# A change to a kernel

A Trainium2 kernel in raw Bass. Each change is traced through the code before it is run; then its result is given, and at the end why.

## The inputs

From the reference program:

~~~python
D_MODEL = 2048
BATCH = 1
SEQ = 128
DEPTH = 2
DEC_BATCH = 1
DEC_SEQ = 256
PAST_LEN = 128
GRID_W = 64
HEAD_DIM = 64
ATTN_W = D_MODEL // 2
N_HEADS = ATTN_W // HEAD_DIM
N_KV_HEADS = 4
GQA_GROUP = N_HEADS // N_KV_HEADS
KV_W = N_KV_HEADS * HEAD_DIM
POOL_W = D_MODEL // 4
POOL_WINDOWS = (2, 4, 8, 16)
POOL_GROUPS = len(POOL_WINDOWS)
POOL_GW = POOL_W // POOL_GROUPS
CONV_W = D_MODEL // 4
CONV_K = 31
MIX_W = ATTN_W + POOL_W + CONV_W
IN_W = ATTN_W + 2 * KV_W + POOL_W + 2 * CONV_W
WINDOW = 128
BLOCK = 128
D_FF = 4 * D_MODEL
ROPE_BASE = 10000.0
EPS = 1e-6
NEG = -1e30
kernel_name = 'hybrid_pool_swa_conformer_flow_step'
_drawn_inputs = setup_inputs
def setup_inputs(seed: int = 0) -> dict:
    key = jax.random.key(seed)
    ks = jax.random.split(key, 24)
    def nrm(k, shape, scale):
        return jax.random.normal(k, shape, jnp.float32) * scale
    return {
        'x_prompt': nrm(ks[0], (BATCH, SEQ, D_MODEL), 1.0),
        'x_sample': nrm(ks[1], (DEC_BATCH, DEC_SEQ, D_MODEL), 1.0),
        'cache_k': nrm(ks[2], (DEC_BATCH, DEPTH, PAST_LEN, N_KV_HEADS, HEAD_DIM), 1.0),
        'cache_v': nrm(ks[3], (DEC_BATCH, DEPTH, PAST_LEN, N_KV_HEADS, HEAD_DIM), 1.0),
        'c': nrm(ks[4], (DEC_BATCH, D_MODEL), 1.0),
        'c_ctx': nrm(ks[5], (D_MODEL,), 1.0),
        'w_ada': nrm(ks[6], (DEPTH, D_MODEL, 6 * D_MODEL), D_MODEL ** -0.5),
        'b_ada': nrm(ks[7], (DEPTH, 6 * D_MODEL), 0.02),
        'g_pre1': 1.0 + nrm(ks[8], (DEPTH, D_MODEL), 0.02),
        'g_post1': 1.0 + nrm(ks[9], (DEPTH, D_MODEL), 0.02),
        'g_pre2': 1.0 + nrm(ks[10], (DEPTH, D_MODEL), 0.02),
        'g_post2': 1.0 + nrm(ks[11], (DEPTH, D_MODEL), 0.02),
        'w_in': nrm(ks[12], (DEPTH, D_MODEL, IN_W), D_MODEL ** -0.5),
        'sink': nrm(ks[13], (DEPTH, N_HEADS), 0.5),
        'w_pool': nrm(ks[14], (DEPTH, POOL_GROUPS, POOL_GW, POOL_GW), POOL_GW ** -0.5),
        'pool_scale': 1.0 + nrm(ks[15], (DEPTH, POOL_W), 0.1),
        'conv_dw': nrm(ks[16], (DEPTH, CONV_K, CONV_W), CONV_K ** -0.5),
        'conv_b': nrm(ks[17], (DEPTH, CONV_W), 0.02),
        'conv_ln_g': 1.0 + nrm(ks[18], (DEPTH, CONV_W), 0.02),
        'conv_ln_b': nrm(ks[19], (DEPTH, CONV_W), 0.02),
        'w_conv_pw': nrm(ks[20], (DEPTH, CONV_W, CONV_W), CONV_W ** -0.5),
        'w_out': nrm(ks[21], (DEPTH, MIX_W, D_MODEL), MIX_W ** -0.5),
        'w_mlp1': nrm(ks[22], (DEPTH, D_MODEL, D_FF), D_MODEL ** -0.5),
        'w_mlp2': nrm(ks[23], (DEPTH, D_FF, D_MODEL), D_FF ** -0.5),
    }
def setup_inputs(seed=0):
    import zlib
    import numpy as np
    out = dict(_drawn_inputs(seed))
    spreads = {}
    factors = {'g_pre1': 2.946,
     'g_post1': 4.326,
     'g_pre2': 4.622,
     'g_post2': 4.843,
     'sink': 64.0,
     'conv_b': 7.116,
     'conv_ln_g': 8.0,
     'conv_ln_b': 8.0,
     'cache_k': 8.0,
     'cache_v': 8.0}
    for name, (base, spread) in spreads.items():
        noise = np.random.default_rng([zlib.crc32(name.encode()), seed]).standard_normal(out[name].shape)
        drawn = base * np.exp(spread * noise) if base else spread * noise
        out[name] = __import__('jax').numpy.asarray(drawn.astype(out[name].dtype))
    for name, factor in factors.items():
        out[name] = (out[name] * factor).astype(out[name].dtype)
    return out
~~~

## The kernel

This version passes the check below. Parts that the changes do not touch are left out, as marked.

~~~python
from contextlib import ExitStack
import concourse.bass as bass
from concourse import mybir
F32 = mybir.dt.float32
F32R = mybir.dt.float32r
ALU = mybir.AluOpType
ACT = mybir.ActivationFunctionType
AX_X = mybir.AxisListType.X
P = 128
D = 2048
DEPTH = 2
CTX, LAT = 128, 256
TOK = CTX + LAT
GROUPS = ((0, 0, CTX), (1, CTX, TOK))
DT = D // P
HD = 64
HEADS, KV_HEADS = 16, 4
IN_W = 3072
D_FF = 4 * D
# ... lines 20 to 22 left out
SCALE = HD ** -0.5
Q0, K0, V0, PU0, CA0, CG0 = 0, 8, 10, 12, 16, 20
SLOTS = 4
UC = 256
CHUNK = 8
CHUNKS = D_FF // P // CHUNK
Q_IN, Q_OUT, Q_MLP = 0, 12, 20
Q_CHUNK = 8
Q_LAYER = Q_MLP + CHUNKS * Q_CHUNK
B_IN, B_OUT, B_MLP = 0, 12, 28
B_CHUNK = 12
B_LAYER = B_MLP + CHUNKS * B_CHUNK
# ... lines 35 to 40 stand in the diff
CONV_OUT = CONV_LAT + LAT
P_HALF = max(POOL_WINDOWS) // 2
POOL_PAD = P_HALF + CTX + 2 * P_HALF + LAT + P_HALF
POOL_LAT = P_HALF + CTX + 2 * P_HALF
BANK_SUM, BANK_VAR, BANK_ADA, BANK_MOD = 4, 5, 6, 7
# ... lines 46 to 49 left out
class Chain:
    def __init__(self, engine, sem):
        self.engine, self.sem, self.n = engine, sem, 0
    def mark(self, instruction):
        instruction.then_inc(self.sem, 1)
        self.n = self.n + 1
        return self.n
    def wait(self, mark):
        self.engine.wait_ge(self.sem, mark)
    def link(self, instruction):
        self.wait(self.mark(instruction))
def backbone(nc, x_prompt, x_sample, cache_k, cache_v, c, c_ctx, w_ada, b_ada, g_pre1, g_post1, g_pre2,
# ... lines 62 to 64 left out
    with ctx:
        def sem(name):
            return ctx.enter_context(nc.semaphore(name))
        base = -(-nc.sbuf_base // 32) * 32
        arena_bytes = nc.sbuf_bytes_remaining // 32 * 32 - 32
        ctx.enter_context(nc.sbuf_tensor("arena", [P, arena_bytes // 4], F32))
        top = [0]
        def at(name, shape, dt, offset):
            return nc.alloc_sbuf_tensor_at(name, [P, *shape], dt, offset=base + offset)
        def new(name, shape, dt=F32):
            size = 4
            for n in shape:
                size *= n
            t = at(name, shape, dt, top[0])
            top[0] += -(-size // 32) * 32
            assert top[0] <= arena_bytes, (name, top[0], arena_bytes)
            return t
        x = new("x", [DT, TOK])
        h_hi = new("h_hi", [DT, TOK], F32R)
        h_lo = new("h_lo", [DT, TOK], F32R)
        z_at = top[0]
        z = new("z", [24, TOK])
        t_at = top[0]
        full = new("full", [DT, TOK])
        hid_hi = at("hid_hi", [CHUNK, TOK], F32R, t_at)
        hid_lo = at("hid_lo", [CHUNK, TOK], F32R, t_at + 4 * CHUNK * TOK)
        raw = new("raw", [SLOTS, 4, UC])
        w_hi = new("w_hi", [SLOTS, 4, UC], F32R)
        w_lo = new("w_lo", [SLOTS, 4, UC], F32R)
        ada_raw = new("ada_raw", [SLOTS, 4, UC])
        ident = new("ident", [P])
        ones = new("ones", [P])
# ... lines 97 to 109 stand in the diff
        nbias = new("nbias", [2, 2])
        sink_in = new("sink_in", [2, 2])
        sink_e = new("sink_e", [2, 2])
        row_sum = new("row_sum", [2, 2])
        rden = new("rden", [2, 2])
# ... lines 115 to 117 left out
        glu = at("glu", [4, CONV_PAD], F32, t_off(0))
        conv = at("conv", [4, CONV_OUT], F32, t_off(4 * CONV_PAD))
        act_in = at("act_in", [4, TOK], F32, t_off(0))
        rot = at("rot", [4, LAT], F32, t_off(prob_n))
        ck = at("ck", [256], F32, t_off(prob_n + 4 * LAT))
        k_out = at("k_out", [256], F32, t_off(prob_n + 4 * LAT + 256))
        cos_t = at("cos_t", [LAT], F32, t_off(2 * prob_n))
# ... lines 125 to 145 left out
        c_rows = at("c_rows", [P], F32, z_at + 4 * 19 * TOK)
        y_rows = at("y_rows", [3, D], F32, t_off(0))
        ps = ctx.enter_context(nc.psum_tensor("ps", [P, 8, 512], F32))
        def sems(names):
            return [sem(n) for n in names.split()]
        raw_landed = [sem(f"raw_landed{s}") for s in range(SLOTS)]
        ada_landed = [sem(f"ada_landed{s}") for s in range(SLOTS)]
        hi_ready, lo_ready, unit_used, acc_free = sems("hi_ready lo_ready unit_used acc_free")
        ada_used, ada_copied, ada_turned, mods_ready = sems("ada_used ada_copied ada_turned mods_ready")
        rows_landed, sinks_landed, x_landed, consts_ready = sems("rows_landed sinks_landed x_landed consts_ready")
        rows_turned, cond_raw, cond_sig, cond_ready, x_turned, x_copied = sems(
            "rows_turned cond_raw cond_sig cond_ready x_turned x_copied")
        sq_ready, sq_used, var_ready, std_ready = sems("sq_ready sq_used var_ready std_ready")
        x_updated, full_ready, h_hi_ready, h_ready = sems("x_updated full_ready h_hi_ready h_ready")
# ... lines 160 to 165 stand in the diff
            "lnv_ready lnstd_ready ln_ready silu_sig conv_act pw_ready pw_hi pw_done")
        pool_summed, pooled, pool_mm, pool_hi, pool_done = sems("pool_summed pooled pool_mm pool_hi pool_done")
        rope_landed, cachev_landed, kv_turned, v_ready, ck_turned, kd_ready, kv_out = sems(
            "rope_landed cachev_landed kv_turned v_ready ck_turned kd_ready kv_out")
        s_ready, nb_ready, p_ready, rden_ready, pn_ready, t_ready, pt_ready, o_ready, o_hi, o_done = sems(
            "s_ready nb_ready p_ready rden_ready pn_ready t_ready pt_ready o_ready o_hi o_done")
        sqh_ready, hidh_ready, hid_ready, added = sems("sqh_ready hidh_ready hid_ready added")
        y_turned, y_copied, y_stored, c_landed, c_turned = sems("y_turned y_copied y_stored c_landed c_turned")
        dve_chain, act_chain, pool_chain = sems("dve_chain act_chain pool_chain")
        def quad(layer, phase):
            return layer * Q_LAYER + phase
        def blk(layer, phase):
            return layer * B_LAYER + phase
        def per_token(t, n, lo=0, hi=TOK):
            return t[:, lo:hi].unsqueeze(1).to_broadcast([P, n, hi - lo])
        block = ctx.enter_context(nc.Block())
        @block.sync
        def _(sp):
            def load_unit(j, q, src, wait=True):
                if wait:
                    sp.wait_ge(lo_ready, 4 * q + j - 3)
                sp.dma_start(raw[:, j % 4, :, :], src).then_inc(raw_landed[j % 4], 16)
            def load_ada(layer, m, j, wait=True):
                n = layer * ADA_BLOCKS + m
                if wait:
                    sp.wait_ge(ada_used, 4 * n + j - 3)
                src = w_ada[layer, 512 * j:512 * j + 512, bass.ds(m * UC, UC)]
                sp.dma_start(ada_raw[:, j, :, :], src.rearrange("(k p) n -> p k n", p=P)).then_inc(ada_landed[j], 16)
            def part(w, layer, row, col):
                return w[layer, bass.ds(row, 512), bass.ds(col, UC)].rearrange("(k p) n -> p k n", p=P)
            def load_blocks(layer, w, q, col, ada):
                for j in range(8):
                    load_unit(j, q, part(w, layer, 512 * (j % 4), col + UC * (j // 4)))
                    if ada is not None:
                        load_ada(ada[0], ada[1] + j // 4, j % 4)
            for g, w in enumerate((c_ctx, c[0])):
                sp.dma_start(c_rows[DT * g:DT * g + DT, :], w.rearrange("(t p) -> t p", p=P)).then_inc(c_landed, 16)
            sp.dma_start(staged[:, 0, :], x_prompt[0, :, :]).then_inc(x_landed, 16)
            sp.dma_start(staged[:, 1:3, :], x_sample[0, :, :].rearrange("(b p) n -> p b n", p=P)).then_inc(x_landed, 16)
            for j in range(4):
                load_ada(0, 0, j, wait=False)
            for j in range(4):
                load_unit(j, 0, part(w_in, 0, 512 * j, CA0 * P), wait=False)
# ... lines 209 to 211 left out
            for layer in range(DEPTH):
                first = layer == 0
# ... lines 214 to 240 left out
                if first:
                    for j in range(4):
                        load_out(0, 0, j)
                    with sp.Fori(0, 3) as i:
# ... lines 245 to 248 left out
                    with sp.Fori(0, 3) as i:
                        for j in range(4):
                            load_ada(0, i + ADA_OUT, j)
                            load_out(i + 1, 1, j)
                    for j in range(4):
                        load_ada(0, ADA_OUT + 3, j)
                else:
                    for half in range(2):
                        with sp.Fori(0, 4) as i:
# ... lines 258 to 273 stand in the diff
                sp.wait_ge(y_copied, g + 1)
                sp.dma_start(outs[b][:, 512 * j:512 * j + 512], y_rows[:, b, 512 * j:512 * j + 512]).then_inc(y_stored, 16)
            sp.wait_ge(y_stored, 16 * 12)
        @block.gpsimd
        def _(pool):
            chain = Chain(pool, pool_chain)
            nc.gpsimd.memset(ones[:, :], 1.0).then_inc(consts_ready, 1)
# ... lines 281 to 296 stand in the diff
            nc.gpsimd.memset(rden[:, 1, 1:2], 0.0).then_inc(added, 1)
            def scale_rest(n, out, src, signal, first):
                pool.wait_ge(rstd_ready, n + 1)
                for i in range(first, 8):
                    nc.gpsimd.tensor_tensor(out[:, 2 * i:2 * i + 2, :], src[:, 2 * i:2 * i + 2, :], per_token(rstd, 2),
                                            ALU.mult).then_inc(signal, 1)
            def add_squares(u, i):
# ... lines 304 to 306 left out
                nc.gpsimd.tensor_tensor(z[:, 16:18, :], z[:, 16:18, :], z[:, 18:20, :], ALU.add).then_inc(psq_added, 1)
            for layer in range(DEPTH):
                scale_rest(4 * layer, full, x, x_scaled, 1)
                pool.wait_ge(h_ready, (2 * layer + 1) * 8)
                pool.dma_start(pw_w[:, :, :], w_conv_pw[layer].rearrange("(k p) n -> p k n", p=P)).then_inc(conv_w_landed, 16)
                pool.dma_start(pool_w[:, :, :], w_pool[layer].rearrange("g c d -> c g d")).then_inc(conv_w_landed, 16)
# ... lines 313 to 318 stand in the diff
                    if k == 0:
                        chain.link(nc.gpsimd.tensor_scalar(out, src, w, pa[:, layer, CONV_B + 3:CONV_B + 4], ALU.mult, ALU.add))
                    else:
                        product = (conv_p0, conv_p1)[k % 2]
                        chain.link(nc.gpsimd.tensor_scalar(product[:, :], src, w, None, ALU.mult))
                        chain.mark(nc.gpsimd.tensor_tensor(out, out, product[:, :], ALU.add))
# ... lines 325 to 329 left out
                pool.wait_ge(acc_free, blk(layer, 6))
                nc.gpsimd.tensor_copy(pool_a[:, :, P_HALF:P_HALF + CTX], z[:, PU0:PU0 + 4, 0:CTX])
                chain.link(nc.gpsimd.tensor_copy(pool_a[:, :, POOL_LAT:POOL_LAT + LAT], z[:, PU0:PU0 + 4, CTX:TOK]))
# ... lines 333 to 356 left out
                for k in range(8):
                    pool.wait_ge(acc_free, blk(layer, B_OUT + 9) + k)
                    dst = z[:, 2 * k:2 * k + 2, :]
                    part = z[:, 2 * k + 8:2 * k + 10, :] if k < 4 else mix_t[:, 2 * k - 8:2 * k - 6, :]
                    nc.gpsimd.tensor_tensor(dst, dst, part, ALU.add).then_inc(mix_added, 1)
# ... lines 362 to 367 left out
                def hidden_squares(ch):
                    with pool.Fori(0, 4) as i:
                        hidden = ch * 4 + i + layer * 32
                        pool.wait_ge(acc_free, ch * B_CHUNK + i + blk(layer, B_MLP + 1))
                        pool.wait_ge(hid_ready, hidden + 1)
                        nc.gpsimd.tensor_tensor(z[:, 18:20, :], z[:, 16:18, :], z[:, 16:18, :], ALU.mult).then_inc(sqh_ready, 1)
                with pool.Fori(0, CHUNKS - 1) as ch:
                    hidden_squares(ch)
                    with pool.Fori(0, 4) as i:
                        for e in range(2):
                            pool.wait_ge(acc_free, blk(layer, B_MLP + 5 + e) + ch * B_CHUNK + i * 2)
                            dst = z[:, bass.ds(i * 4 + 2 * e, 2), :]
                            nc.gpsimd.tensor_tensor(dst, dst, z[:, 20 + 2 * e:22 + 2 * e, :], ALU.add).then_inc(added, 1)
                hidden_squares(CHUNKS - 1)
                for k in range(8):
                    pool.wait_ge(acc_free, blk(layer, B_MLP + 5) + (CHUNKS - 1) * B_CHUNK + k)
                    dst, e = z[:, 2 * k:2 * k + 2, :], 2 * (k % 2)
                    nc.gpsimd.tensor_tensor(dst, dst, z[:, 20 + e:22 + e, :], ALU.add).then_inc(added, 1)
# ... lines 386 to 389 left out
        def _(act):
# ... lines 391 to 394 left out
            def eight_units(q, evict, prefetch=8, before=None):
                for j in range(8):
                    if before and j in before:
                        before[j]()
                    act.wait_ge(unit_used, 4 * q + (j + 1))
                    if j in evict:
                        evict[j]()
                    if j < prefetch:
                        w_high(j, q + 1)
            def copy_out(pair, tile):
                nc.scalar.activation(z[:, bass.ds(tile, 2), :], ps[:, 2 * pair:2 * pair + 2, 0:TOK], ACT.Copy).then_inc(acc_free, 1)
# ... lines 406 to 419 left out
            def root(n):
                act.wait_ge(var_ready, n + 1)
                nc.scalar.activation(rstd[:, :], rstd[:, :], ACT.Sqrt).then_inc(std_ready, 1)
            def h_high(m):
                for i in range(8):
                    act.wait_ge(full_ready, 8 * m + i + 1)
                    nc.scalar.activation(h_hi[:, 2 * i:2 * i + 2, :], full[:, 2 * i:2 * i + 2, :], ACT.Copy).then_inc(h_hi_ready, 1)
# ... lines 427 to 445 left out
            for layer in range(DEPTH):
# ... lines 447 to 454 left out
                act.wait_ge(acc_free, blk(layer, 4))
# ... lines 456 to 461 left out
                def ln_root():
                    act.wait_ge(lnv_ready, layer + 1)
                    nc.scalar.activation(rstd[:, :], rstd[:, :], ACT.Sqrt).then_inc(lnstd_ready, 1)
# ... lines 465 to 477 left out
                for t in range(4):
                    act.wait_ge(pw_ready, 4 * layer + t + 1)
                    nc.scalar.activation(h_hi[:, 12 + t, :], ps[:, t, 0:TOK], ACT.Copy).then_inc(pw_hi, 1)
# ... lines 481 to 496 left out
                def out_high(s):
                    pair, what = STEPS[s]
                    act.wait_ge(o_ready, layer * len(STEPS) + s + 1)
                    nc.scalar.activation(h_hi[:, pair, P * what:P * what + P], ps[:, BANK_MOD, 256:384], ACT.Copy).then_inc(o_hi, 1)
                def side_unit(s):
# ... lines 502 to 504 left out
                    if u % 2:
# ... lines 506 to 508 left out
                        nc.scalar.activation(dst, ps[:, 0:2, 0:TOK], ACT.Copy).then_inc(acc_free, 1)
# ... lines 510 to 537 left out
                def relu_out(pair, tile, ch, b):
                    hidden = ch * 4 + b
                    act.wait_ge(sqh_ready, hidden + (32 * layer + 1))
                    nc.scalar.activation(z[:, 16:18, :], ps[:, 2 * pair:2 * pair + 2, 0:TOK], ACT.Relu).then_inc(acc_free, 1)
                    act.wait_ge(acc_free, blk(layer, B_MLP + 1) + ch * B_CHUNK + b)
                    nc.scalar.activation(hid_hi[:, bass.ds(tile, 2), :], z[:, 16:18, :], ACT.Square).then_inc(hidh_ready, 1)
                def sum_out(pair, n):
                    act.wait_ge(added, n + 1)
                    nc.scalar.activation(z[:, 20 + 2 * pair:22 + 2 * pair, :], ps[:, 2 * pair:2 * pair + 2, 0:TOK],
                                         ACT.Copy).then_inc(acc_free, 1)
                def up(ch, q):
                    with act.Fori(0, 2) as i:
                        eight_units(q + i * 2, {3: lambda: relu_out(0, i * 4, ch, i * 2),
                                                7: lambda: relu_out(1, i * 4 + 2, ch, i * 2 + 1)})
                def down(ch, q, i, prefetch=8):
                    n = 64 * layer + ch * 8 + i * 4
                    eight_units(q + 4 + i * 2, {2 * k + 1: (lambda k=k: sum_out(k % 2, n + k)) for k in range(4)}, prefetch)
# ... lines 555 to 568 left out
                act.wait_ge(hid_ready, 32 * (layer + 1) + 1)
# ... lines 570 to 579 left out
        def _(dve):
            chain = Chain(dve, dve_chain)
            def w_low(j, q):
                dve.wait_ge(hi_ready, 4 * q + (j + 1))
                nc.vector.tensor_tensor(w_lo[:, j % 4, :, :], raw[:, j % 4, :, :], w_hi[:, j % 4, :, :].bitcast(F32),
                                        ALU.subtract).then_inc(lo_ready, 1)
            def ada_copy(n):
                dve.wait_ge(ada_used, 4 * n + 4)
                nc.vector.tensor_copy(ada_s[:, :], ps[:, BANK_ADA, 0:UC]).then_inc(ada_copied, 1)
            def ada_mods(layer, m, n):
                dve.wait_ge(ada_turned, n + 1)
                nc.vector.tensor_tensor(mods[:, layer, bass.ds(m * 2, 2), :],
                                        ps[:, BANK_MOD, 0:4].rearrange("p (t g) -> p t g", g=2),
                                        pb[:, layer, bass.ds(m * 2, 2)].unsqueeze(2).to_broadcast([P, 2, 2]),
                                        ALU.add).then_inc(mods_ready, 1)
            def eight_units(q, before=None, after=None, prefetch=8):
                for j in range(8):
                    for f in (before or {}).get(j, ()):
                        f()
                    if j < prefetch:
                        w_low(j, q + 1)
                    for f in (after or {}).get(j, ()):
                        f()
            def ada_pair(layer, m):
                n = layer * ADA_BLOCKS + m
                return ({3: [lambda: ada_copy(n)], 4: [lambda: ada_mods(layer, m, n)], 7: [lambda: ada_copy(n + 1)]},
                        {7: [lambda: ada_mods(layer, m + 1, n + 1)]})
            def inverse_root(n):
# ... lines 608 to 611 left out
                nc.vector.tensor_scalar(rstd[:, :], ps[:, BANK_SUM, 0:TOK], 1.0 / D, EPS, ALU.mult, ALU.add).then_inc(var_ready, 1)
                dve.wait_ge(std_ready, n + 1)
                nc.vector.reciprocal(rstd[:, :], rstd[:, :]).then_inc(rstd_ready, 1)
# ... lines 615 to 630 left out
            def build_h(m, layer, k, shift):
                def low(i):
                    dve.wait_ge(h_hi_ready, 8 * m + i + 1)
                    nc.vector.tensor_tensor(h_lo[:, 2 * i:2 * i + 2, :], full[:, 2 * i:2 * i + 2, :],
                                            h_hi[:, 2 * i:2 * i + 2, :].bitcast(F32), ALU.subtract).then_inc(h_ready, 1)
                mark = scaled(full, x, 0)
                for i in range(8):
# ... lines 638 to 641 left out
                    for t in (2 * i, 2 * i + 1):
                        for g, a, b in GROUPS:
                            last = nc.vector.tensor_scalar(full[:, t, a:b], full[:, t, a:b], coef[:, k, t, g:g + 1],
                                                           mods[:, layer, shift + t, g:g + 1], ALU.mult, ALU.add)
# ... lines 646 to 650 left out
                return pa[:, layer, g0:g0 + DT].unsqueeze(2).to_broadcast([P, DT, 2])
            def scale_coef(k, layer, sc, g0):
                chain.link(nc.vector.scalar_tensor_tensor(out=coef[:, k, :, :], in0=mods[:, layer, sc:sc + DT, :], scalar=1.0,
                                                          in1=gain(k, layer, g0), op0=ALU.add, op1=ALU.mult))
            def gate_coef(k, layer, g, g0):
# ... lines 656 to 662 stand in the diff
            last.then_inc(cond_ready, 1)
            dve.wait_ge(rows_turned, 1)
            for layer in range(DEPTH):
                nc.vector.tensor_copy(pa[:, layer, :], ps[:, layer, 0:ROWS_A])
                nc.vector.tensor_copy(pb[:, layer, :], ps[:, layer, 128:224])
                chain.link(nc.vector.tensor_copy(pc[:, layer, :], ps[:, layer, 256:380]))
            dve.wait_ge(sinks_landed, 16)
            chain.link(nc.vector.tensor_scalar(nsinks[:, :, :], sinks[:, :, :], -1.0, None, ALU.mult))
            for j in range(4):
                w_low(j, 0)
            for a, b in ((0, 4), (4, 8)):
                with dve.Fori(a, b) as m:
                    ada_copy(m)
                    ada_mods(0, m, m)
# ... lines 677 to 680 left out
            n0 = chain.n
            with dve.Fori(0, 8) as i:
# ... lines 683 to 685 left out
                dve.wait_ge(mods_ready, i + 9)
# ... lines 687 to 696 left out
                nc.vector.tensor_tensor(h_lo[:, bass.ds(i * 2, 2), :], full[:, bass.ds(i * 2, 2), :],
                                        h_hi[:, bass.ds(i * 2, 2), :].bitcast(F32), ALU.subtract).then_inc(h_ready, 1)
            chain.n = n0 + 8
            for layer in range(DEPTH):
                first = layer == 0
                n_mods = ADA_BLOCKS * layer
                if not first:
                    dve.wait_ge(mods_ready, 2 * ADA_BLOCKS)
# ... lines 705 to 715 left out
                n0 = chain.n
                with dve.Fori(0, 3) as i:
# ... lines 718 to 720 left out
                    def tap(k):
                        src, out = glu[:, bass.ds(i, 1), k:k + CONV_OUT], conv_odd[:, :, :] if k % 2 else done
# ... lines 723 to 734 left out
                    before, after = ada_pair(0, i * 2 + ADA_QKV) if first else ({}, {})
# ... lines 736 to 754 left out
                def variance():
                    dve.wait_ge(csq_used, layer + 1)
                    nc.vector.tensor_scalar(rstd[:, :], ps[:, BANK_VAR, 0:TOK], 1.0 / 512, EPS, ALU.mult, ALU.add).then_inc(lnv_ready, 1)
# ... lines 758 to 765 left out
                def silu():
                    dve.wait_ge(silu_sig, layer + 1)
                    nc.vector.tensor_tensor(act_in[:, :, :], act_in[:, :, :], z[:, CG0:CG0 + 4, :], ALU.mult).then_inc(conv_act, 1)
                before, after = ada_pair(0, ADA_QKV + 6) if first else ({}, {})
# ... lines 770 to 787 left out
                for g in range(4):
                    dve.wait_ge(pool_hi, 4 * layer + g + 1)
                    nc.vector.scalar_tensor_tensor(out=h_lo[:, 8 + g, :], in0=ps[:, g, 0:TOK],
                                                   scalar=pa[:, layer, POOL_S + g:POOL_S + g + 1],
                                                   in1=h_hi[:, 8 + g, :].bitcast(F32), op0=ALU.mult, op1=ALU.subtract).then_inc(pool_done, 1)
# ... lines 793 to 796 left out
                for a in range(2):
                    for b in range(2):
                        last = nc.vector.tensor_copy(kdv[64 * b:64 * b + 64, :, a, TOK:512],
                                                     ps[64 * a:64 * a + 64, BANK_MOD, 256:512].rearrange("p (t n) -> p t n", n=P))
                last.then_inc(kd_ready, 1)
# ... lines 802 to 807 stand in the diff
                    k = s % 2
                    dve.wait_ge(s_ready, done + s + 1)
                    n = TOK if what else CTX
                    if what:
                        m = ps[:, 2:4, (P if what == 1 else 0):][:, :, 0:P]
                        chain.link(nc.vector.tensor_tensor(m, m, masks[:, what - 1, :].unsqueeze(1).to_broadcast([P, 2, P]), ALU.add))
                    chain.link(nc.vector.reduce_max(row_max[:, k, :], ps[:, 2:4, 0:n], AX_X))
                    chain.link(nc.vector.scalar_tensor_tensor(out=nbias[:, k, :], in0=row_max[:, k, :], scalar=-SCALE,
                                                              in1=nsinks[:, layer, 2 * pair:2 * pair + 2], op0=ALU.mult, op1=ALU.min))
                    nc.vector.tensor_tensor(sink_in[:, k, :], nbias[:, k, :], sinks[:, layer, 2 * pair:2 * pair + 2], ALU.add).then_inc(nb_ready, 1)
                def denominator(s):
                    k = s % 2
                    dve.wait_ge(p_ready, done + s + 1)
                    chain.link(nc.vector.tensor_tensor(row_sum[:, k, :], row_sum[:, k, :], sink_e[:, k, :], ALU.add))
# ... lines 822 to 870 left out
                with dve.Fori(0, 2) as i:
                    eight_units(quad(layer, Q_OUT + 4) + i * 2, *(ada_pair(0, i * 2 + ADA_OUT) if first else ()))
                dve.wait_ge(mods_ready, n_mods + ADA_BLOCKS)
# ... lines 874 to 879 left out
                dve.wait_ge(x_updated, 8 * (2 * layer + 1))
                build_h(2 * layer + 1, layer, 2, SH2)
                def hidden_low(tile, n):
                    dve.wait_ge(hidh_ready, n + 1)
# ... lines 884 to 912 stand in the diff
        @block.tensor
        def _(pe):
            def unit(j, q, pair, kt, hi, lo, begin, end):
                pe.wait_ge(lo_ready, 4 * q + (j + 1))
                for k in range(4):
                    for t in range(2):
                        for i, (w, v) in enumerate(((w_hi, hi), (w_hi, lo), (w_lo, hi))):
                            last = nc.tensor.matmul(ps[:, 2 * pair + t, 0:TOK], w[:, j % 4, k, P * t:P * t + P], v[:, kt + k, :],
                                                    start=begin and k == 0 and i == 0, stop=end and k == 3 and i == 2)
                last.then_inc(unit_used, 1)
            def ada_unit(n, j):
                pe.wait_ge(ada_landed[j], 16 * (n + 1))
                if j == 0 and not (isinstance(n, int) and n == 0):
                    pe.wait_ge(ada_copied, n)
                for g in range(4):
                    last = nc.tensor.matmul(ps[32 * g:32 * g + 32, BANK_ADA, 0:UC], cond[:, 4 * j + g, :], ada_raw[:, j, g, :],
                                            start=j == 0, stop=j == 3)
                last.then_inc(ada_used, 1)
            def ada_turn(n):
                pe.wait_ge(ada_copied, n + 1)
                if not (isinstance(n, int) and n == 0):
                    pe.wait_ge(mods_ready, n)
                for t in range(2):
                    last = nc.tensor.matmul(ps[:, BANK_MOD, 2 * t:2 * t + 2], ada_s[:, P * t:P * t + P], sel[:, :],
                                            start=True, stop=True)
                last.then_inc(ada_turned, 1)
            def ada_beside(m, j):
                if j == 3:
                    ada_turn(m)
                for n, u in {0: ((0, 0), (0, 1)), 1: ((0, 2),), 2: ((0, 3),), 3: ((1, 0),), 4: ((1, 1),),
                             5: ((1, 2),), 6: ((1, 3),), 7: ()}[j]:
# ... lines 944 to 949 stand in the diff
                        pe.wait_ge(acc_free, b + (j // 4 - 1))
                    if h_base is not None and j < 4:
                        pe.wait_ge(h_ready, h_base + 2 * j + 2)
                    unit(j, q, j // 4, 4 * (j % 4), h_hi, h_lo, j % 4 == 0, j % 4 == 3)
                    if ada is not None:
                        ada_beside(ada, j)
                    if after and j in after:
                        after[j]()
            def sum_pair(n, i):
                pe.wait_ge(sq_ready, 8 * n + i + 1)
                for t in range(2):
                    last = nc.tensor.matmul(ps[:, BANK_SUM, 0:TOK], ones[:, :], z[:, 20 + 2 * (i % 2) + t, :],
# ... lines 962 to 966 left out
            def sum_result_squares(u):
                for i, t in enumerate((20, 21, 16, 17)):
                    if i == 0:
                        pe.wait_ge(psq_ready, 8 * (u + 1))
                    if i == 2:
# ... lines 972 to 978 stand in the diff
            for g in range(12):
                b, j = divmod(g, 4)
                if g >= 2:
                    pe.wait_ge(x_copied, g - 1)
                for t in range(4):
                    last = nc.tensor.transpose(ps[:, 2 + g % 2, P * t:P * t + P], staged[:, b, P * (4 * j + t):P * (4 * j + t + 1)], ident[:, :])
                last.then_inc(x_turned, 1)
            pe.wait_ge(cond_ready, 1)
            for m in range(4):
                for j in range(4):
                    ada_unit(m, j)
# ... lines 990 to 1002 left out
            for layer in range(DEPTH):
                first = layer == 0
# ... lines 1005 to 1024 left out
                two_blocks(quad(layer, Q_IN + 10), blk(layer, B_IN + 10), ADA_QKV + 6 if first else None,
                           after={0: ln_sums, 2: ln_squares})
# ... lines 1027 to 1035 left out
                for g in range(4):
                    pe.wait_ge(acc_free, blk(layer, B_OUT) - (1 if g < 2 else 0))
                    nc.tensor.matmul(ps[:, g, 0:TOK], pool_w[:, g, :], z[:, PU0 + g, :], start=True, stop=True).then_inc(pool_mm, 1)
                pe.wait_ge(rope_landed, 48 * (layer + 1))
                pe.wait_ge(mods_ready, ADA_MIX if first else DEPTH * ADA_BLOCKS)
# ... lines 1041 to 1070 left out
                def mix(s):
# ... lines 1072 to 1077 left out
                    if first:
                        pe.wait_ge(mods_ready, ADA_MIX + 2 * ((s + 1) // 3) + min((s + 1) % 3, 1))
# ... lines 1080 to 1084 left out
                def side_unit(s):
                    u = 2 * STEPS[s][0] + STEPS[s][1] - 1
                    if u % 2 == 0:
                        pe.wait_ge(acc_free, blk(layer, B_OUT) + u // 2)
# ... lines 1089 to 1093 left out
                for s in range(len(STEPS) + 1):
# ... lines 1095 to 1114 left out
                    if first and s and not what:
                        ada_turn(m - 1)
                    if s:
                        mix(s - 1)
                with pe.Fori(0, 2) as i:
                    q, b = quad(layer, Q_OUT + 4) + i * 2, blk(layer, B_OUT + 8) + i * 4
                    for j in range(8):
                        if j % 2 == 0:
                            pe.wait_ge(acc_free, b + (j // 2 - 1))
                        if j < 2:
                            pe.wait_ge(o_done, done + 12 * (j + 1))
                        unit(j, q, (j // 2 + 1) % 2, 4 * (j % 2), h_hi, h_lo, j % 2 == 0, j % 2 == 1)
                        if first:
                            ada_beside(i * 2 + ADA_OUT, j)
# ... lines 1129 to 1149 stand in the diff
                pe.wait_ge(x_updated, 24 + 2 * j + 2)
                if g >= 4:
                    pe.wait_ge(y_copied, g - 3)
                for t in range(4):
                    last = nc.tensor.transpose(ps[:, g % 4, P * t:P * t + P], x[:, 4 * j + t, P * b:P * b + P], ident[:, :])
                last.then_inc(y_turned, 1)
_INS = ["x_prompt", "x_sample", "cache_k", "cache_v", "c", "c_ctx", "w_ada", "b_ada", "g_pre1", "g_post1", "g_pre2",
        "g_post2", "w_in", "sink", "w_pool", "pool_scale", "conv_dw", "conv_b", "conv_ln_g", "conv_ln_b", "w_conv_pw",
        "w_out", "w_mlp1", "w_mlp2"]
# ... lines 1159 to 1193 left out
~~~

## The check

Each version is built for the chip and then run in the instruction-level simulator with its race detector on. The run must end, and the outputs must be finite and agree with the reference within bounds. A version can fail by a data race, a semaphore race, a deadlock, NaN or inf, wrong values, a read of memory that it has not written, or a refusal by the build. The simulator fills memory that was never written with NaN and refuses most reads of bytes that still belong to an earlier tile. The race detector takes semaphore waits and drains, with what follows from them, as order. Queue order serves between TensorE's matmuls and transposes, except in the row-tile case below; on another engine it does not order a compute instruction's write after an earlier compute instruction's read, whatever the distance. It also counts as data races, when nothing orders them, two engines on one PSUM bank and 32-partition quadrant, reads included; two matmuls from different row tiles of one tiling mode into one bank and quadrant; and two Pool instructions in which different Q7 cores both read or both write the same 16 partitions, the cores being counted from each operand's start partition. A wait on an engine's compute instruction covers its earlier compute instructions. Most reads of SBUF or PSUM bytes last written under another tensor's name are refused, padding included.

## Change 1, to the kernel above

~~~diff
--- before.py
+++ after.py
@@ -35,6 +35,7 @@
 ADA_BLOCKS = 6 * D // UC
 SH1, SC1, G1, SH2, SC2, G2 = (DT * i for i in range(6))
 ADA_CU, ADA_QKV, ADA_MIX, ADA_OUT = 16, 20, 28, 44
+ADA_OF_QUAD = {1: 0, 2: 1, 3: 2, 5: 3, 6: 4, 7: 5}
 C_HALF = TAPS // 2
 CONV_PAD = C_HALF + CTX + 2 * C_HALF + LAT + C_HALF
 CONV_LAT = CTX + 2 * C_HALF
@@ -97,13 +98,15 @@
         sel = new("sel", [2])
         cond = new("cond", [DT, 32])
         mods = new("mods", [DEPTH, 6 * DT, 2])
-        rstd = new("rstd", [TOK])
-        ada_s = new("ada_s", [UC])
+        sums_at = top[0]
+        ada_sums = new("ada_sums", [2, 2, UC])
+        rstd = at("rstd", [TOK], F32, sums_at)
+        ada_s = at("ada_s", [UC], F32, sums_at + 4 * TOK)
+        masks = at("masks", [2, P], F32, sums_at + 4 * (TOK + UC))
         pa = new("pa", [DEPTH, ROWS_A])
         pb = new("pb", [DEPTH, 6 * DT])
         pc = new("pc", [DEPTH, 4 * TAPS])
         coef = new("coef", [4, DT, 2])
-        masks = new("masks", [2, P])
         sinks = new("sinks", [DEPTH, HEADS])
         nsinks = new("nsinks", [DEPTH, HEADS])
         row_max = new("row_max", [2, 2])
@@ -160,6 +163,7 @@
         conv_w_landed, pads_ready, sig_ready, conv_ready, ln_sum, cen_ready, csq_ready, csq_used = sems(
             "conv_w_landed pads_ready sig_ready conv_ready ln_sum cen_ready csq_ready csq_used")
         glu_ready, edge_landed, mix_added = sems("glu_ready edge_landed mix_added")
+        masks_ready = sem("masks_ready")
         psq_ready, psq_added, psq_summed, rstd_ready, z_scaled, x_scaled = sems(
             "psq_ready psq_added psq_summed rstd_ready z_scaled x_scaled")
         lnv_ready, lnstd_ready, ln_ready, silu_sig, conv_act, pw_ready, pw_hi, pw_done = sems(
@@ -258,16 +262,16 @@
                             for j in range(4):
                                 load_out(i, half, j)
                 with sp.Fori(0, CHUNKS) as ch:
-                    q = quad(layer, Q_MLP) + ch * Q_CHUNK
-                    with sp.Fori(0, 2) as i:
-                        load_blocks(layer, w_mlp1, q + i * 2, ch * (CHUNK * P) + i * (2 * UC),
-                                    (1, ch * 6 + i * 2) if first else None)
-                    with sp.Fori(0, 2) as i:
-                        for j in range(8):
-                            load_unit(j, q + 4 + i * 2, part(w_mlp2, layer, ch * (CHUNK * P) + 512 * (j % 2),
-                                                             i * (4 * UC) + UC * (j // 2)))
-                            if first and j < 4:
-                                load_ada(1, ch * 6 + 4 + i, j)
+                    for k in range(Q_CHUNK):
+                        q = quad(layer, Q_MLP + k) + ch * Q_CHUNK
+                        for j in range(4):
+                            if k < 4:
+                                src = part(w_mlp1, layer, 512 * j, ch * (CHUNK * P) + UC * k)
+                            else:
+                                src = part(w_mlp2, layer, ch * (CHUNK * P) + 512 * (j % 2), 2 * UC * (k - 4) + UC * (j // 2))
+                            load_unit(j, q, src)
+                            if first and k % 4:
+                                load_ada(1, ch * 6 + ADA_OF_QUAD[k], j)
             outs = [y_prompt[0, :, :], y_sample[0, 0:P, :], y_sample[0, P:2 * P, :]]
             for g in range(12):
                 j, b = divmod(g, 3)
@@ -281,16 +285,11 @@
             nc.gpsimd.memset(cond[:, :, :], 0.0).then_inc(consts_ready, 1)
             chain.link(nc.gpsimd.memset(ident[:, :], 0.0))
             chain.link(nc.gpsimd.memset(sel[:, :], 0.0))
-            chain.link(nc.gpsimd.memset(masks[:, :, :], 0.0))
             nc.gpsimd.affine_select(out=ident[:, :], in_=ident[:, :], compare_op=ALU.not_equal, fill=1.0, base=0,
                                     pattern=[[-1, P]], channel_multiplier=1).then_inc(consts_ready, 1)
             for i in range(4):
                 chain.link(nc.gpsimd.affine_select(out=sel[:, :], in_=sel[:, :], compare_op=ALU.not_equal, fill=1.0,
                                                    base=-32 * i, pattern=[[-1, 2]], channel_multiplier=1))
-            for i in range(2):
-                nc.gpsimd.affine_select(out=masks[:, i, :], in_=masks[:, i, :], compare_op=ALU.is_ge,
-                                        fill=-1e30 / SCALE, base=0, pattern=[[2 * i - 1, P]],
-                                        channel_multiplier=1 - 2 * i).then_inc(consts_ready, 1)
             nc.gpsimd.memset(rden[:, 0, 0:1], 0.0).then_inc(sqh_ready, 1)
             nc.gpsimd.memset(rden[:, 0, 1:2], 0.0).then_inc(hid_ready, 1)
             nc.gpsimd.memset(rden[:, 1, 0:1], 0.0).then_inc(added, 1)
@@ -313,6 +312,12 @@
                 nc.gpsimd.memset(glu[:, :, 0:C_HALF], 0.0).then_inc(pads_ready, 1)
                 nc.gpsimd.memset(glu[:, :, C_HALF + CTX:C_HALF + CONV_LAT], 0.0).then_inc(pads_ready, 1)
                 nc.gpsimd.memset(glu[:, :, C_HALF + CONV_OUT:CONV_PAD], 0.0).then_inc(pads_ready, 1)
+                pool.wait_ge(mods_ready, ADA_CU if layer == 0 else 2 * ADA_BLOCKS)
+                chain.link(nc.gpsimd.memset(masks[:, :, :], 0.0))
+                for i in range(2):
+                    nc.gpsimd.affine_select(out=masks[:, i, :], in_=masks[:, i, :], compare_op=ALU.is_ge,
+                                            fill=-1e30 / SCALE, base=0, pattern=[[2 * i - 1, P]],
+                                            channel_multiplier=1 - 2 * i).then_inc(masks_ready, 1)
                 pool.wait_ge(glu_ready, layer + 1)
                 for k in range(TAPS):
                     src, out, w = glu[:, 3, k:k + CONV_OUT], conv[:, 3, :], pc[:, layer, 4 * k + 3:4 * k + 4]
@@ -656,7 +661,7 @@
                 chain.link(nc.vector.tensor_tensor(coef[:, k, :, :], mods[:, layer, g:g + DT, :], gain(k, layer, g0), ALU.mult))
             dve.wait_ge(c_turned, 1)
             nc.vector.tensor_copy(cond_t[:, 0, :], ps[:, BANK_SUM, 0:2 * DT]).then_inc(cond_raw, 1)
-            dve.wait_ge(consts_ready, 5)
+            dve.wait_ge(consts_ready, 3)
             dve.wait_ge(cond_sig, 1)
             for g in range(2):
                 last = nc.vector.tensor_tensor(cond[:, :, g], cond_t[:, 0, DT * g:DT * g + DT], cond_t[:, 1, DT * g:DT * g + DT], ALU.mult)
@@ -802,6 +807,7 @@
                 for t in range(4):
                     dve.wait_ge(pw_hi, 4 * layer + t + 1)
                     nc.vector.tensor_tensor(h_lo[:, 12 + t, :], ps[:, t, 0:TOK], h_hi[:, 12 + t, :].bitcast(F32), ALU.subtract).then_inc(pw_done, 1)
+                dve.wait_ge(masks_ready, 2 * (layer + 1))
                 done = layer * len(STEPS)
                 def stats(s):
                     pair, what = STEPS[s]
@@ -884,29 +890,45 @@
                     dve.wait_ge(sqh_ready, n + 2)
                     nc.vector.tensor_tensor(hid_lo[:, bass.ds(tile, 2), :], z[:, 18:20, :], hid_hi[:, bass.ds(tile, 2), :].bitcast(F32),
                                             ALU.subtract).then_inc(hid_ready, 1)
-                def up(ch, q):
-                    with dve.Fori(0, 2) as i:
-                        before, after = ada_pair(1, ch * 6 + i * 2) if first else ({}, {})
-                        n = ch * 4 + i * 2 + 32 * layer
-                        after[3] = [lambda: hidden_low(i * 4, n)]
-                        after[7] = [lambda: hidden_low(i * 4 + 2, n + 1)] + list(after.get(7, []))
-                        eight_units(q + i * 2, before, after)
-                def down(ch, q, i, prefetch=8):
-                    m = ch * 6 + i + 4
-                    n = m + ADA_BLOCKS
-                    before = {4: [lambda: ada_copy(n)], 6: [lambda: ada_mods(1, m, n)]} if first else {}
-                    eight_units(q + 4 + i * 2, before, {}, prefetch)
+                def ada_products(ch, block, j, mark0):
+                    n, k0 = ch * 6 + (ADA_BLOCKS + block), mark0 + 28 * block + 7 * j
+                    dve.wait_ge(ada_landed[j], 16 * (n + 1))
+                    if j == 0:
+                        dve.wait_ge(ada_turned, n - 1)
+                    for o in range(8):
+                        k, g = divmod(o, 2)
+                        out = ada_sums[:, block % 2, g, :]
+                        if o == 1 and j:
+                            dve.wait_ge(ada_used, 4 * n + j)
+                        elif o > 1 or j:
+                            dve.wait_ge(dve_chain, k0 + (o - 1 if o > 1 else 0))
+                        if j or k:
+                            op = nc.vector.scalar_tensor_tensor(out=out, in0=ada_raw[:, j, k, :], scalar=cond[:, 4 * j + k, g:g + 1],
+                                                                in1=out, op0=ALU.mult, op1=ALU.add)
+                        else:
+                            op = nc.vector.tensor_scalar(out, ada_raw[:, j, k, :], cond[:, 4 * j + k, g:g + 1], None, ALU.mult)
+                        op.then_inc(ada_used if o == 7 else dve_chain, 1)
+                def mlp_quad(ch, k, mark0, prefetch=4):
+                    for j in range(4):
+                        if j < prefetch:
+                            w_low(j, ch * Q_CHUNK + quad(layer, Q_MLP + k + 1))
+                        if k < 4 and j == 3:
+                            hidden_low(2 * k, ch * 4 + (k + 32 * layer))
+                        if first and k + 1 in ADA_OF_QUAD:
+                            ada_products(ch, ADA_OF_QUAD[k + 1], j, mark0)
+                        if first and k in ADA_OF_QUAD and j == 2:
+                            m = ch * 6 + ADA_OF_QUAD[k]
+                            ada_mods(1, m, m + ADA_BLOCKS)
                 last_layer = layer == DEPTH - 1
+                n0 = chain.n
                 with dve.Fori(0, CHUNKS - 1 if last_layer else CHUNKS) as ch:
-                    q = quad(layer, Q_MLP) + ch * Q_CHUNK
-                    up(ch, q)
-                    with dve.Fori(0, 2) as i:
-                        down(ch, q, i)
+                    for k in range(Q_CHUNK):
+                        mlp_quad(ch, k, ch * 168 + n0)
+                if first:
+                    chain.n = n0 + CHUNKS * 168
                 if last_layer:
-                    ch, q = CHUNKS - 1, quad(layer, Q_MLP) + (CHUNKS - 1) * Q_CHUNK
-                    up(ch, q)
-                    down(ch, q, 0)
-                    down(ch, q, 1, prefetch=4)
+                    for k in range(Q_CHUNK):
+                        mlp_quad(CHUNKS - 1, k, 0, prefetch=0 if k == Q_CHUNK - 1 else 4)
                 inverse_root(4 * layer + 3)
                 residual(2 * layer + 1, 3)
                 dve.wait_ge(x_updated, 8 * (2 * layer + 2))
@@ -944,6 +966,14 @@
                     ada_unit(m + n, u)
                 if j == 7:
                     ada_turn(m + 1)
+            def turn_sums(n, buffer):
+                pe.wait_ge(ada_used, 4 * n + 4)
+                pe.wait_ge(mods_ready, n)
+                for t in range(2):
+                    for g in range(2):
+                        last = nc.tensor.matmul(ps[:, BANK_MOD, 2 * t + g:2 * t + g + 1], ada_sums[:, buffer, g, P * t:P * t + P],
+                                                ones[:, 0:1], start=True, stop=True)
+                last.then_inc(ada_turned, 1)
             def two_blocks(q, b, ada=None, h_base=None, after=None):
                 for j in range(8):
                     if j % 4 == 0 and not (isinstance(b, int) and b + j // 4 <= 1):
@@ -972,7 +1002,7 @@
                         pe.wait_ge(psq_added, 6 * (u + 1))
                     last = nc.tensor.matmul(ps[:, BANK_SUM, 0:TOK], ones[:, :], z[:, t, :], start=i == 0, stop=i == 3)
                 last.then_inc(psq_summed, 1)
-            pe.wait_ge(consts_ready, 5)
+            pe.wait_ge(consts_ready, 3)
             pe.wait_ge(c_landed, 32)
             nc.tensor.transpose(ps[:, BANK_SUM, 0:2 * DT], c_rows[0:2 * DT, :], ident[0:2 * DT, 0:2 * DT]).then_inc(c_turned, 1)
             pe.wait_ge(x_landed, 32)
@@ -1129,21 +1159,23 @@
                 sum_result_squares(2 * layer)
                 sum_squares(2 * layer + 1)
                 with pe.Fori(0, CHUNKS) as ch:
-                    q, b = quad(layer, Q_MLP) + ch * Q_CHUNK, blk(layer, B_MLP) + ch * B_CHUNK
-                    with pe.Fori(0, 2) as i:
-                        two_blocks(q + i * 2, b + i * 2, ch * 6 + i * 2 + ADA_BLOCKS if first else None, 16 * layer + 8)
-                    with pe.Fori(0, 2) as i:
-                        n = ch * 6 + i + (4 + ADA_BLOCKS)
-                        for j in range(8):
-                            if j % 2 == 0:
-                                pe.wait_ge(acc_free, b + i * 4 + (4 + j // 2 - 1))
-                            if j < 2:
-                                pe.wait_ge(hid_ready, ch * 4 + (32 * layer + 1 + 2 * (j + 1)))
-                            unit(j, q + 4 + i * 2, j // 2 % 2, 4 * (j % 2), hid_hi, hid_lo, j % 2 == 0, j % 2 == 1)
-                            if first and j < 4:
-                                ada_unit(n, j)
-                            if first and j == 5:
-                                ada_turn(n)
+                    for k in range(Q_CHUNK):
+                        q, b = ch * Q_CHUNK + quad(layer, Q_MLP + k), ch * B_CHUNK + blk(layer, B_MLP)
+                        for j in range(4):
+                            if k < 4:
+                                if j == 0:
+                                    pe.wait_ge(acc_free, b + (k - 1))
+                                if k == 0:
+                                    pe.wait_ge(h_ready, 16 * layer + 8 + 2 * j + 2)
+                                unit(j, q, k % 2, 4 * j, h_hi, h_lo, j == 0, j == 3)
+                            else:
+                                if j % 2 == 0:
+                                    pe.wait_ge(acc_free, b + (4 + 2 * (k - 4) + j // 2 - 1))
+                                if k == 4 and j < 2:
+                                    pe.wait_ge(hid_ready, ch * 4 + (32 * layer + 1 + 2 * (j + 1)))
+                                unit(j, q, j // 2, 4 * (j % 2), hid_hi, hid_lo, j % 2 == 0, j % 2 == 1)
+                            if first and k in ADA_OF_QUAD and j == 1:
+                                turn_sums(ch * 6 + (ADA_OF_QUAD[k] + ADA_BLOCKS), ADA_OF_QUAD[k] % 2)
                 sum_result_squares(2 * layer + 1)
             for g in range(12):
                 j, b = divmod(g, 3)
~~~

### Trace

**Step 1. Hunks.**
1. `ADA_OF_QUAD` maps quads 1,2,3,5,6,7 to blocks 0..5.
2. New `ada_sums` [2,2,256]; `rstd`, `ada_s` and `masks` become aliases inside it.
3. New semaphore `masks_ready`.
4. SP: MLP loads go quad by quad; `load_ada(1, ch*6+ADA_OF_QUAD[k], j)` when `k % 4`.
5. Pool: the mask build leaves the preamble with two `consts_ready` increments.
6. Pool: masks are rebuilt per layer after a `mods_ready` wait.
7. DVE: `consts_ready` 5 → 3.
8. DVE: waits `masks_ready` ≥ 2(layer+1).
9. DVE: `ada_products` and `mlp_quad` replace `up`/`down`; `ada_copy` leaves the MLP.
10. PE: `turn_sums` reads `ada_sums` into `BANK_MOD`.
11. PE: `consts_ready` 5 → 3.
12. PE: MLP loop by quad, `turn_sums` at j == 1.

**Step 2. Layout.** `ada_sums` holds 1024 floats: buffer 0 is 0..511, buffer 1 is 512..1023. `rstd` takes 0..383, `ada_s` 384..639, `masks` 640..895, all inside. The old three took 896 floats, so growth is 512 bytes. Buffer 0 overlies `rstd` and half of `ada_s`; buffer 1 overlies the other half and `masks`.

**Step 3. `consts_ready`.** The increments left are `ones`, `cond` and the `ident` select: 3, as both waits ask. The old count 5 came after the four `sel` selects; count 3 comes before them. Does PE read `sel` unordered? The reader is `ada_turn`, first at n = 0, after `ada_copied` ≥ 1. That follows `ada_used` ≥ 4, which follows `ada_landed` and `cond_ready`, which follows `consts_ready` ≥ 3, `cond_sig` and `c_turned`. None of these printed waits falls on a Pool instruction later than the `ident` select. The four writes signal only `pool_chain`, whose printed waiter is Pool. The later Pool memsets raise `sqh_ready`, `hid_ready` and `added`, whose printed waits are all in the MLP. Pool's `scale_rest` raises `x_scaled` after `sel`, but its consumers lead to `h_ready`. The PE lines 990 to 1002 that call the first `ada_turn` are left out, as are ACT lines 427 to 445. On DVE the printed order is `ada_copy(m)`, `ada_mods(0, m, m)` for m = 0..7 with no Pool wait between, and `ada_mods` needs `ada_turned` ≥ 1. The preamble's `h_lo` loop needs those mods, so `h_ready` cannot precede the first turn. On the printed lines the Pool write of `sel` and the PE read of `sel[:, :]` have lost their only order. The values would arrive in time; the detector counts waits, not time.

**Step 4. Mask rebuild.** Layer 0: Pool memsets `masks` after `h_ready` ≥ 8 and `mods_ready` ≥ 16. Those bytes have no earlier user, and `ada_s` ends at 639. The selects follow `chain.link(memset)` and write disjoint halves. DVE reads after `masks_ready` ≥ 2. Layer 1: `mods_ready` ≥ 96 follows `ada_turned` ≥ 96, the last PE read of buffer 1, so the memset is ordered and the name is restored before `stats`.

**Step 5. Counting `ada_products`.** Each call increments `dve_chain` seven times (o = 0..6) and `ada_used` once. A block gives 28, six give 168, matching `ch * 168 + n0`. For j = 0, op o (2..7) waits k0+o−1, the mark of op o−2, the last writer of the same g. For j > 0, op 0 waits k0, the mark of the earlier op 6; op 1 waits `ada_used` ≥ 4n+j, the earlier op 7. With n = 48, `ada_used` starts at 192 and ends at 196, which `turn_sums` asks (4n+4). The last block, n = 95, ends at 384. SP's `ada_used` ≥ 4n+j−3 is op 7 of block n−1, slot j, and that wait covers the earlier reads of `ada_raw`.

**Step 6. First products against aliases.** At ch = 0, k = 0, DVE writes buffer 0 over `rstd` and `ada_s`. The last PE read of `ada_s` is turn 47; the j == 0 wait is only `ada_turned` ≥ 47, but `dve.wait_ge(mods_ready, n_mods + ADA_BLOCKS)` = 48 stands earlier and implies 48. Pool's reads of `rstd` in `scale_rest` signal `x_scaled`; the waits sit in the omitted lines 638 to 641. DVE's own read in `scaled(full, x, 0)` returns a mark whose wait is also omitted. Buffer 1 overwrites `masks`, last read by a `chain.link`ed add, which closes that side. Ops 0 and 1 at j = 0 are plain `tensor_scalar` writes, so no foreign name is read.

**Step 7. Buffer reuse and return.** Block n writes after `ada_turned` ≥ n−1, the turn of n−2, which used the same buffer; six blocks per chunk keep the parity. After the loop `inverse_root` rewrites `rstd`; `ada_mods` of block 95 has waited `ada_turned` ≥ 96. `ada_s` is unused in layer 1, since `first` is false.

**Step 8. `turn_sums` in PSUM.** Four single matmuls with start and stop write columns 0..3 of bank 7. The Trainium skill, page "PSUM — Partial Sum Buffer", states that a first matmul clears bits and not data, so earlier columns survive. Column 2t+g matches the `(t g)` view of `ada_mods`. `mods_ready` ≥ n keeps PE off the bank during DVE's read. The sum over partitions of w·cond is the wanted product. How the builder treats a one-column fp32 moving operand, the Trainium skill does not say.

**Step 9. Deadlock?** SP in quad k issues `load_unit(j, q)`, needing `lo_ready` ≥ 4q+j−3, from `w_low(j, q−1)` in DVE's quad k−2. It then issues `load_ada` of block A[k], consumed in DVE's quad k−1 and needing products of the earlier block, done in quad k−2 or before. DVE's quad k−1 runs `w_low(j, q)` before `ada_products(j)`, in SP's order. PE's turn at k, j = 1 needs products from DVE's quad k−1. DVE's `ada_mods` at k, j = 2 needs PE's unit 1 of quad k, whose `w_low` came in quad k−1. `hidden_low(2k)` at j = 3 needs PE's quad k complete, which has its turn inputs. At k = 4, `hid_ready` ≥ ch·4+3 and +5 come from `hidden_low` 1 and 3, as before. No cycle forms.

**Step 10. Dropped waits and indices.** `h_ready` at k == 0 covers all four j, up to 16·layer+16. The `acc_free` values b+k−1 and b+4+2(k−4)+j//2−1 equal the old ones. The `w_mlp2` column 512(k−4)+256(j//2) matches i·1024+256(j//2) over eight units. In the last chunk of the last layer quad 7 prefetches nothing, as `prefetch=4` did over eight units.

**Step 11. Weighing.** The MLP rewrite closes in its counts, names and cycles. The `sel` write of step 3 lacks a printed order before the first `ada_turn`, on every schedule, and is met in the preamble. The `rstd` overwrite in step 6 rests on omitted lines and would come later. The forecast is a data race on `sel` between Pool and PE.

Verdict before the run: it fails with a data race (chance of passing: 14 in 100).

### Result

The version failed with a data race.

~~~text
RaceCondition: Single-core race (core 0)
READ(sel_62) without proper synchronization with prior op WRITE(sel_62) which is Pool instruction #14, but this READ is only synchronized with Pool instructions through #10.
Prior Instruction I-1859 :  PL TensorScalarAffineSelect out=[dt.float32@sel_62_set:[[2, 128], [1, 2]]] in=[R[Pool_val_1065353216_1860], dt.float32@sel_62_set:[[2, 128], [1, 2]]] base=-96 pattern=[[-1, 2]] channel_multiplier=1 compare_op=AluOpType.not_equal fill_value=nan  update:S[pool_chain]++1
Current Instruction I-9410 :  PE Matmult wait:S[ada_copied]>=1 out=[dt.float32@ps_set+3584:[[4096, 128], [1, 2]]] in=[dt.float32@sel_62_set:[[2, 128], [1, 2]], dt.float32@ada_s_67_set:[[256, 128], [1, 128]]] start_tensor_calc=True stop_tensor_calc=True tile_size=(128, 128) tile_position=(0, 0) 
~~~

## Trying a fix

Step 3 already found this fault. The Pool write #14 is the `sel` select with `base=-96`; the PE read is the first `ada_turn`, waiting `ada_copied` >= 1. Coverage through #10 stops four instructions short, matching the four selects behind `ident`'s. Issuing them before `ident`'s signal keeps three `consts_ready` increments.

~~~diff
--- before.py
+++ after.py
@@ -286,9 +286,9 @@
             chain.link(nc.gpsimd.memset(ident[:, :], 0.0))
             chain.link(nc.gpsimd.memset(sel[:, :], 0.0))
-            nc.gpsimd.affine_select(out=ident[:, :], in_=ident[:, :], compare_op=ALU.not_equal, fill=1.0, base=0,
-                                    pattern=[[-1, P]], channel_multiplier=1).then_inc(consts_ready, 1)
             for i in range(4):
                 chain.link(nc.gpsimd.affine_select(out=sel[:, :], in_=sel[:, :], compare_op=ALU.not_equal, fill=1.0,
                                                    base=-32 * i, pattern=[[-1, 2]], channel_multiplier=1))
+            nc.gpsimd.affine_select(out=ident[:, :], in_=ident[:, :], compare_op=ALU.not_equal, fill=1.0, base=0,
+                                    pattern=[[-1, P]], channel_multiplier=1).then_inc(consts_ready, 1)
             nc.gpsimd.memset(rden[:, 0, 0:1], 0.0).then_inc(sqh_ready, 1)
             nc.gpsimd.memset(rden[:, 0, 1:2], 0.0).then_inc(hid_ready, 1)
~~~

PE and DVE wait for `consts_ready` >= 3, whose third increment now belongs to a Pool instruction after all `sel` writes, each of them linked. The counts of `consts_ready` and `pool_chain` and all addresses stay the same, and no cycle is added. The remaining risk is a hidden fault later: the overwrite of `rstd` by `ada_sums` rests on left-out waits, and the one-column matmuls have not yet been reached. The printed counts favour a pass. Chance of passing: 80 in 100.

The patched version passed the check.

The run confirms that the four `sel` selects are now ordered before the first `ada_turn`, and that the `rstd` overwrite and one-column matmuls pass the simulator; it was not run on a chip. The patch cures the fault. It keeps the whole change and gives up only the early `ident` signal, so the first transpose again waits for `sel`, as it did before the change. No other printed place needs mending.

## Why change 1 failed

The rule comes from the check: only semaphore waits and drains, with what follows from them, order a Pool write before a PE read.

Before the change, the two `masks` selects stood behind the `sel` selects and brought `consts_ready` to 5, so the old waits for 5 covered `sel` as well, though its own writes signal only `pool_chain`.

The Trainium skill, page "Trainium Architecture — The Big Picture", says engines synchronize only through semaphores, so the order is missing on a chip too; whether PE would ever arrive before the four selects finish was not tested.

The trace in hindsight. Step 3 decided it, and it holds. It rested on left-out PE and ACT lines; the message settles that they add no later Pool order. Its remark "The values would arrive in time" was a guess, not run.

Step 6 rested on left-out waits for the overwrite of `rstd` by `ada_sums`; the patched version keeps those lines unchanged and the detector accepts them. Step 8's doubt about the one-column fp32 operand is settled for the build and the simulator only.

To carry over. When a change removes or moves the last increments of a counting semaphore and lowers the waits to match, list every earlier read and write on that engine that the old final increment covered, and check that each still precedes the new final increment or is ordered by another wait before the access that conflicts with it.
